# A change to a kernel

A Trainium2 kernel in raw Bass. Each change is traced through the code before it is run; then its result is given, and at the end why.

## The inputs

From the reference program:

~~~python
D_MODEL = 1024
BATCH = 1
SEQ = 1024
DEPTH = 2
CHUNK = 64
QBLOCK = 128
ROPE_THETA = 10000.0
EPS = 1e-6
MLA_HEADS = 8
MLA_Q_LORA = 384
MLA_KV_LORA = 256
MLA_NOPE = 64
MLA_ROPE = 32
MLA_V = 64
DSA_HEADS = 8
DSA_HEAD_DIM = 64
DSA_IDX_HEADS = 4
DSA_IDX_DIM = 64
DSA_TOPK_MAX = 256
SWA_HEADS = 8
SWA_KV_HEADS = 2
SWA_HEAD_DIM = 64
SWA_WINDOW = 128
SWA_WINDOW_CHUNKS = SWA_WINDOW // CHUNK
N_BRANCHES = 3
D_FF = 2048
CONV_WIDTH = 3
IN_SPLITS = (
    MLA_Q_LORA, MLA_KV_LORA, MLA_ROPE,
    DSA_HEADS * DSA_HEAD_DIM, DSA_HEAD_DIM, DSA_HEAD_DIM,
    DSA_IDX_HEADS * DSA_IDX_DIM, DSA_IDX_DIM, DSA_IDX_HEADS,
    SWA_HEADS * SWA_HEAD_DIM, SWA_KV_HEADS * SWA_HEAD_DIM, SWA_KV_HEADS * SWA_HEAD_DIM,
    N_BRANCHES * D_MODEL,
)
IN_WIDTH = sum(IN_SPLITS)
kernel_name = "hybrid_mla_dsa_swa_convffn_encoder"
_drawn_inputs = setup_inputs
def setup_inputs(seed: int = 0) -> dict:
    key = jax.random.key(seed)
    ks = jax.random.split(key, 24)
    L, D = DEPTH, D_MODEL
    def w(k, shape, fan_in):
        return jax.random.normal(k, shape, jnp.float32) * (fan_in ** -0.5)
    def gain(k, shape):
        return 1.0 + 0.05 * jax.random.normal(k, shape, jnp.float32)
    return {
        "x": jax.random.normal(ks[0], (BATCH, SEQ, D), jnp.float32),
        "attn_norm": gain(ks[1], (L, D)),
        "w_in": w(ks[2], (L, D, IN_WIDTH), D),
        "b_gate": 0.1 * jax.random.normal(ks[3], (L, N_BRANCHES * D), jnp.float32),
        "mla_q_norm": gain(ks[4], (L, MLA_Q_LORA)),
        "mla_w_uq": w(ks[5], (L, MLA_Q_LORA, MLA_HEADS * (MLA_NOPE + MLA_ROPE)), MLA_Q_LORA),
        "mla_kv_norm": gain(ks[6], (L, MLA_KV_LORA)),
        "mla_w_ukv": w(ks[7], (L, MLA_KV_LORA, MLA_HEADS * (MLA_NOPE + MLA_V)), MLA_KV_LORA),
        "swa_sinks": 0.5 * jax.random.normal(ks[8], (L, SWA_HEADS), jnp.float32),
        "w_branch_mla": w(ks[9], (L, MLA_HEADS * MLA_V, D), MLA_HEADS * MLA_V),
        "w_branch_dsa": w(ks[10], (L, DSA_HEADS * DSA_HEAD_DIM, D), DSA_HEADS * DSA_HEAD_DIM),
        "w_branch_swa": w(ks[11], (L, SWA_HEADS * SWA_HEAD_DIM, D), SWA_HEADS * SWA_HEAD_DIM),
        "w_out": w(ks[12], (L, D, D), D),
        "ffn_norm": gain(ks[13], (L, D)),
        "w_up": w(ks[14], (L, D, D_FF), D),
        "w_gate": w(ks[15], (L, D, D_FF), D),
        "conv_w": w(ks[16], (L, CONV_WIDTH, D_FF), CONV_WIDTH),
        "conv_b": 0.1 * jax.random.normal(ks[17], (L, D_FF), jnp.float32),
        "w_down": w(ks[18], (L, D_FF, D), D_FF),
        "final_norm": gain(ks[19], (D,)),
    }
def setup_inputs(seed=0):
    import zlib
    import numpy as np
    out = dict(_drawn_inputs(seed))
    spreads = {}
    factors = {'b_gate': 6.681, 'mla_q_norm': 8.0, 'mla_kv_norm': 7.002, 'swa_sinks': 8.0}
    for name, (base, spread) in spreads.items():
        noise = np.random.default_rng([zlib.crc32(name.encode()), seed]).standard_normal(out[name].shape)
        drawn = base * np.exp(spread * noise) if base else spread * noise
        out[name] = __import__('jax').numpy.asarray(drawn.astype(out[name].dtype))
    for name, factor in factors.items():
        out[name] = (out[name] * factor).astype(out[name].dtype)
    return out
~~~

## The kernel

This version passes the check below. Parts that the changes do not touch are left out, as marked.

~~~python
from contextlib import ExitStack
import concourse.bass as bass
from concourse import mybir
import numpy as np
F32 = mybir.dt.float32
F32R = mybir.dt.float32r
BF16 = mybir.dt.bfloat16
ALU = mybir.AluOpType
ACT = mybir.ActivationFunctionType
AX = mybir.AxisListType
P = 128
D = 1024
T = 1024
HALF = 512
DEPTH = 2
KD = D // P
NB = T // P
CHUNK = 64
FF = 2048
NF = FF // P
FG = 8
GROUPS = NF // FG
HEADS = 8
PAIRS = HEADS // 2
# ... lines 25 to 36 left out
MISC_ROPE, MISC_IW, MISC_V = 0, 32, 64
# ... lines 38 to 44 left out
NW = W_FFN + GROUPS * (2 * FG + KD)
# ... lines 46 to 53 left out
assert NW % 2 == 0 and ND % 2 == 0
S_AN, S_FN, S_BG, S_QN, S_KVN, S_CW, S_CB = 0, 8, 16, 40, 43, 45, 93
NS = S_CB + NF
IDX_BLOCKS = range(TOPK // P, NB)
# ... lines 58 to 66 stand in the diff
    with ExitStack() as ctx:
        def sem(name):
            return ctx.enter_context(nc.semaphore(name))
        def small(name, shape, dt=F32):
            return ctx.enter_context(nc.sbuf_tensor(name, shape, dt))
        ident = small("ident", [P, P])
        ones = small("ones", [P, P])
        masks_all = small("masks_all", [2, P + 2 * 256 + P], BF16)
        selr, masks = masks_all[:, 0:P], masks_all[:, P:]
        sm = small("sm", [P, NS])
# ... lines 77 to 83 stand in the diff
        def put(name, shape, dt, off):
            assert base + off + 4 * int(np.prod(shape[1:])) <= nc.sbuf_usable_end, name
            return nc.alloc_sbuf_tensor_at(name, shape, dt, offset=base + off)
        K = 1024
        TB = 0
        RING = TB + 16448
        RX = RING + 24 * K
        RH = RX + 32 * K
        RG = RH + 64 * K
# ... lines 93 to 107 left out
        xt = put("xt", [P, KD, T], F32, RX)
        bias = put("bias", [P, boff(NB)], F32, RX)
# ... lines 110 to 116 stand in the diff
        mlo = put("mlo", [P, KD, T], F32R, RH + 32 * K)
        chi = put("chi", [P, CQ, T], F32R, RH)
        craw = put("craw", [P, CQ, T], F32, RH + 12 * K)
        clo = put("clo", [P, CQ, T], F32R, RH + 12 * K)
        khi = put("khi", [P, CKV, T], F32R, RH + 24 * K)
        kraw = put("kraw", [P, CKV, T], F32, RH + 32 * K)
# ... lines 123 to 132 stand in the diff
        vraw = put("vraw", [P, T], F32, RH + 54 * K)
        csq = put("csq", [P, T], F32, RH + 54 * K)
        csum = put("csum", [P, T], F32, RH + 58 * K)
# ... lines 136 to 141 left out
        ohi = put("ohi", [P, PAIRS, T], F32R, RG + 32 * K)
        olo = put("olo", [P, PAIRS, T], F32R, RG + 48 * K)
# ... lines 144 to 148 left out
        dps = ctx.enter_context(nc.psum_tensor("dps", [P, 2, T], F32))
        tps = ctx.enter_context(nc.psum_tensor("tps", [P, T], F32))
        ops = ctx.enter_context(nc.psum_tensor("ops", [P, T], F32))
# ... lines 152 to 178 left out
        v_turned = sem("v_turned")
# ... lines 180 to 191 left out
        v_set = sem("v_set")
        v_done = sem("v_done")
        q_roped = sem("q_roped")
        logits = sem("logits")
        max_done = sem("max_done")
        exp_done = sem("exp_done")
# ... lines 198 to 206 stand in the diff
        merged = sem("merged")
        sum_high = sem("sum_high")
# ... lines 209 to 228 left out
        ffn_gelu = sem("ffn_gelu")
        ffn_high = sem("ffn_high")
# ... lines 231 to 247 stand in the diff
            eng.sem_inc(passed, 1)
        block = ctx.enter_context(nc.Block())
        @block.gpsimd
        def _(pool):
            total = DEPTH * NW
# ... lines 253 to 269 left out
        def _(sp):
# ... lines 271 to 278 left out
            def rotated(dst, src, s):
                for r in range(4):
                    o = r ^ 1
                    sp.dma_start(dst[32 * r:32 * r + 32], src[32 * o:32 * o + 32]).then_inc(s, 16)
            def queries(L, br, j, tile):
# ... lines 284 to 290 stand in the diff
                        if br == SWA:
                            sp.wait_ge(tile_free, L * ND + D_SWA + n + 1)
# ... lines 293 to 295 left out
            with sp.Fori(0, DEPTH) as L:
# ... lines 297 to 323 left out
                queries(L, SWA, 0, SQ_)
                with sp.Fori(1, PAIRS) as j:
# ... lines 326 to 339 stand in the diff
                queries(L, DSA, 0, DQ)
                with sp.Fori(1, PAIRS) as j:
# ... lines 342 to 348 stand in the diff
                    k = 2 * b + u
                    sp.wait_ge(out_scaled, k + 1)
# ... lines 351 to 355 left out
        def _(pe):
            pe.sem_inc(w_used, 1)
            def dense(w, u, wcol, kt, hi, lo, free, slot, ready=None, landed=True):
# ... lines 359 to 361 left out
                first = True
                for k in range(kt):
# ... lines 364 to 366 left out
                    for a, b in ((wh, hi), (wh, lo), (wl, hi)):
                        for h in range(2):
                            mm = pe.matmul(dps[:, slot, h * HALF:(h + 1) * HALF], a,
# ... lines 370 to 374 left out
                            first = False
# ... lines 376 to 378 left out
            def statistics(count, src, ps, waited):
                pe.wait_ge(waited[0], waited[1])
                for h in range(2):
                    mm = pe.matmul(ps[:, h * HALF:(h + 1) * HALF], ones[:], src[:, h * HALF:(h + 1) * HALF],
                                   start=True, stop=True)
# ... lines 384 to 457 stand in the diff
                        for e in range(2):
                            n = 2 * u + e
                            dense(L * NW + w0 + 2 * i + u, u, lambda k, e=e: slice((e * PAIRS + k) * P, (e * PAIRS + k + 1) * P),
                                  PAIRS, ohi, olo, L * ND + d0 + 4 * i + n + 1, n % 2, landed=(e == 0))
            pe.wait_ge(const_in, 48)
            pe.wait_ge(const_set, 3)
            with pe.Fori(0, DEPTH) as L:
# ... lines 465 to 478 left out
                for b in IDX_BLOCKS:
                    for h in range(4):
# ... lines 481 to 483 left out
                        nk = (b + 1) * P
                        for c in range(0, nk, HALF):
                            e = min(c + HALF, nk)
                            mm = pe.matmul(ips[s % 2][:, c:e], iq[r, h // 2, b * P:(b + 1) * P], iq[r, 2, c:e],
# ... lines 488 to 495 left out
                pe.wait_ge(v_done, 6 * L + 1)
                wait_apart(pe, k_roped, 2 * L + 1)
                halves = (slice(0, 64), slice(64, P))
# ... lines 499 to 505 stand in the diff
                wait_apart(pe, lat_low, 5 * (L + 1))
                with pe.Fori(0, PAIRS) as j:
                    w, d = wb + W_MLAP + 2 * j, db + D_MLAP + 4 * j
                    dense(w, 0, lambda k: slice(k * 256, k * 256 + P), CQ, chi, clo, d + 1, 0)
                    dense(w, 0, lambda k: slice(k * 256 + P, k * 256 + 2 * P), CQ, chi, clo, d + 2, 1, landed=False)
# ... lines 511 to 533 stand in the diff
                with pe.Fori(1, KD // 2) as i:
                    for u in range(2):
                        dense(wb + W_OUT + 2 * i + u, u, eighth, KD, mhi, mlo, db + D_OUT + 2 * i + u + 1, u)
                statistics(stat_done, xsum, tps, (summed, KD + 3 * KD * L + KD))
# ... lines 538 to 550 left out
        def _(act_):
# ... lines 552 to 554 left out
            def norm(L, q, g0):
                norm_scale(q, None)
                act_.wait_ge(small_in, 32 * (L + 1))
                for k in range(KD):
                    act_.wait_ge(scaled, KD * q + k + 1)
                    act_.activation(hhi[:, k, :], tt[:, k % 2, :], ACT.Copy, scale=sm[:, g0 + k:g0 + k + 1]).then_inc(norm_high, 1)
# ... lines 561 to 587 stand in the diff
                if k >= 2:
                    act_.wait_ge(summed, k - 1)
                squares(None, k, k % 2, k)
            with act_.Fori(0, DEPTH) as L:
# ... lines 592 to 600 left out
                for s in range(4 * NIDX):
                    nk = (IDX_BLOCKS[s // 4] + 1) * P
# ... lines 603 to 607 left out
                with act_.Fori(0, 3 * KD // 2) as i:
                    for u in range(2):
                        act_.wait_ge(tile_done, db + GATE + 2 * i + u + 1)
                        act_.wait_ge(stored[u], 16 * (NPROJ // 2) * L + 16 * (GATE // 2) + 16 * i + 16)
                        act_.activation(stage[:, u, :], dps[:, u, :], ACT.Sigmoid,
                                        bias=sm[:, bass.ds(S_BG + 2 * i + u, 1)]).then_inc(tile_free, 1)
# ... lines 614 to 628 left out
                with act_.Fori(0, PAIRS) as j:
                    d = db + D_MLAP + 4 * j
                    for h, q in enumerate((qb, qm1)):
                        act_.wait_ge(tile_done, d + h + 1)
                        act_.activation(q[0:64, :], dps[0:64, h, :], ACT.Copy, scale=MLA_SCALE).then_inc(mq_nope, 1)
                    act_.wait_ge(tile_done, d + 3)
                    act_.activation(kb[0:64, :], dps[0:64, 0, :], ACT.Copy).then_inc(mk_nope, 1)
# ... lines 636 to 642 stand in the diff
                    attention(L, DSA, j)
                for k in range(KD):
                    act_.wait_ge(merged, 2 + 2 * KD * (L + 1))
                    act_.activation(mhi[:, k, :], acc[:, k, :], ACT.Copy).then_inc(sum_high, 1)
# ... lines 647 to 656 left out
                with act_.Fori(0, GROUPS) as g:
                    dg = db + D_FFN + g * (2 * FG + KD)
                    wait_apart(act_, summed, KD + 3 * KD * L + KD + KD * g)
                    with act_.Fori(0, FG) as f:
# ... lines 661 to 664 left out
                        act_.activation(conv[:], dps[:, 0, :], ACT.Identity,
                                        bias=sm[:, bass.ds(S_CB + FG * g + f, 1)],
                                        scale=sm[:, bass.ds(S_CW + 2 * NF + FG * g + f, 1)]).then_inc(tile_free, 1)
# ... lines 668 to 675 left out
            for k in range(KD):
                act_.wait_ge(scaled, KD * 2 * DEPTH + k + 1)
                if k >= 2:
                    act_.wait_ge(out_saved[k % 2], 16 * (k // 2))
                act_.activation(stage[:, k % 2, :], tt[:, k % 2, :], ACT.Copy, scale=fn[:, k:k + 1]).then_inc(out_scaled, 1)
# ... lines 681 to 690 stand in the diff
            dve.tensor_copy(masks_all[:], mask32[:]).then_inc(const_set, 1)
            def rstd(q):
                dve.wait_ge(root_done, q + 1)
                dve.reciprocal(rt[:], rt[:]).then_inc(rstd_done, 1)
# ... lines 695 to 710 left out
            def add_square(n, slot):
                dve.wait_ge(squared, n + 1)
                if not (isinstance(n, int) and n == 0):
# ... lines 714 to 768 stand in the diff
                for t, tab in ((1, sinT), (0, cosT)):
                    dve.scalar_tensor_tensor(qs[:, t, :], qs[:, t, :], HEAD_SCALE, tab[:], ALU.mult,
                                             ALU.mult).then_inc(rope_mul, 1)
                dve.wait_ge(rope_mul, m + 2)
                dve.tensor_tensor(qb[:], qs[:, 0, :], qs[:, 1, :], ALU.add).then_inc(q_roped, 1)
            def rope_at(L, br):
                return L * 26 + 6 + (0 if br == SWA else 10) + 2
            def rope_keys(L, br, n):
                dve.wait_ge(k_in, 80 * (n + 1))
                dve.tensor_tensor(tmpo[:], tmpo[:], sinT[:], ALU.mult).then_inc(rope_mul, 1)
# ... lines 779 to 790 stand in the diff
                        n = 2 * i + u
# ... lines 792 to 805 left out
            with dve.Fori(0, DEPTH) as L:
# ... lines 807 to 810 left out
                for t in range(3):
                    dve.tensor_tensor(iqr[:, t, :], iqr[:, t, :], sinT[:], ALU.mult).then_inc(rope_mul, 1)
                    dve.tensor_tensor(iq[:, t, :], iq[:, t, :], cosT[:], ALU.mult).then_inc(rope_mul, 1)
# ... lines 814 to 820 stand in the diff
                s = 0
                for n, b in enumerate(IDX_BLOCKS):
                    nk = (b + 1) * P
# ... lines 824 to 845 left out
                first = boff(IDX_BLOCKS[0])
                dve.tensor_scalar(bias[:, first:boff(NB)], bias[:, first:boff(NB)], TAKEN, HIDDEN, ALU.not_equal,
                                  ALU.mult).then_inc(bias_done, 1)
                dve.memset(bias[:, 0:first], 0.0).then_inc(bias_done, 1)
                dve.wait_ge(bias_done, 4 * L + 2)
                for b in range(IDX_BLOCKS[0]):
                    dve.memset(bias[0:64, boff(b + 1) - CHUNK:boff(b + 1)], HIDDEN).then_inc(bias_done, 1)
# ... lines 853 to 868 stand in the diff
                merge(L, SWA, D_SWA)
                dve.wait_ge(tile_done, db + D_MLAP)
                for c, (raw, hi, lo, kt, g0, k0) in enumerate(((craw, chi, clo, CQ, S_QN, 0),
# ... lines 872 to 898 left out
                with dve.Fori(0, PAIRS) as j:
                    d = db + D_MLAP + 4 * j
                    for h, q in enumerate((qb, qm1)):
# ... lines 902 to 904 left out
                        dve.scalar_tensor_tensor(q[64:96, :], dps[64:96, h, :], MLA_SCALE, ropeM[64:96, :], ALU.mult,
                                                 ALU.mult).then_inc(mq_mul, 1)
                        dve.wait_ge(mq_mul, n + 1)
                        dve.scalar_tensor_tensor(rope_t[64:96, :], dps[96:128, h, :], MLA_SCALE, ropeM[96:128, :],
                                                 ALU.mult, ALU.mult).then_inc(tile_free, 1)
# ... lines 910 to 920 stand in the diff
                merge(L, DSA, D_DSA)
                for k in range(KD):
                    dve.wait_ge(sum_high, KD * L + k + 1)
                    dve.tensor_tensor(mlo[:, k, :], acc[:, k, :], mhi[:, k, :].bitcast(F32),
                                      ALU.subtract).then_inc(sum_low, 1)
# ... lines 926 to 968 left out
def _layout(inp):
    f = {k: np.ascontiguousarray(np.asarray(v, dtype=np.float32)) for k, v in inp.items()}
    arange = np.arange
    seg, at = {}, 0
# ... lines 973 to 978 left out
    cols = [seg["iq"], seg["ik"], seg["ik"], seg["kr"], seg["iw"], pad(28), seg["dv"], *twin(seg["sq"]), seg["sk"],
            seg["sv"], seg["cq"], seg["ckv"], seg["dk"], seg["dk"], *twin(seg["dq"]), seg["g"]]
    cols = np.concatenate(cols)
# ... lines 982 to 998 left out
        qcols = np.concatenate([np.concatenate([h * 96 + arange(96), h * 96 + swap]) for h in range(HEADS)])
# ... lines 1000 to 1005 left out
        wall.append(np.stack([padded(tq), padded(tkv)], axis=1).reshape(2 * PAIRS, P, 1024))
# ... lines 1007 to 1016 left out
    col = lambda a: a.reshape(-1, P).T
# ... lines 1018 to 1036 left out
    masks = np.zeros((2, 2 * 256 + P), np.float32)
    for first in range(2):
# ... lines 1039 to 1051 left out
def kernel(**inputs):
# ... lines 1053 to 1056 left out
    for name, a in _layout(inputs).items():
        arrays[f"in_{name}"] = a
        args.append(nc.dram_tensor(f"in_{name}", a.shape, mybir.dt.from_np(a.dtype), kind="ExternalInput").ap())
    args.append(nc.dram_tensor("out_t", (KD, P, T), F32, kind="ExternalOutput").ap())
# ... lines 1061 to 1064 left out
~~~

## The check

Each version is built for the chip and then run in the instruction-level simulator with its race detector on. The run must end, and the outputs must be finite and agree with the reference within bounds. A version can fail by a data race, a semaphore race, a deadlock, NaN or inf, wrong values, a read of memory that it has not written, or a refusal by the build. The simulator fills memory that was never written with NaN and refuses most reads of bytes that still belong to an earlier tile.

## Change 1, to the kernel above

~~~diff
--- before.py
+++ after.py
@@ -58,9 +58,14 @@
 NIDX = len(IDX_BLOCKS)
 SWA, MLA, DSA = 0, 1, 2
 GATE_OF = (2, 0, 1)
-UNITS = 2 * NB
+PIECES = 2 * NB
+TOGETHER = {SWA: ((0, 1, 2, 3), (4, 5, 6, 7)), MLA: ((7,), (6, 0), (5, 1), (4, 2), (3,))}
+TOGETHER[DSA] = TOGETHER[MLA]
+WINDOW = 256
 def boff(b):
     return P * b * (b + 1) // 2
+def width(br, blocks):
+    return sum(WINDOW if br == SWA else (b + 1) * P for b in blocks)
 def encoder_kernel(nc, x, wall, smalls, fnorm, sinks, tables, ident_h, masks_h, out):
     proj = nc.dram_tensor("proj_scratch", (NPROJ, P, T), F32).ap()
     xs = nc.dram_tensor("x_scratch", (P, KD, T), F32).ap()
@@ -77,7 +82,9 @@
         fn = small("fn", [P, KD])
         sk = small("sk", [1, 2 * HEADS])
         eps = small("eps", [P, 1])
-        nmax = small("nmax", [P, 4])
+        nmax = small("nmax", [P, 16])
+        psum_row = small("psum_row", [P, 16])
+        pinv = small("pinv", [P, 16])
         iw = small("iw", [P, NB, 4])
         m8 = small("m8", [P, NIDX, 8])
         base = (nc.sbuf_base + 63) // 64 * 64
@@ -110,7 +117,6 @@
         qb = put("qb", [P, T], F32, RX + 18 * K)
         kb = put("kb", [P, T], F32, RX + 22 * K)
         tmpo = put("tmpo", [P, T], F32, RX + 26 * K)
-        rec = put("rec", [P, HALF], F32, RX + 30 * K)
         hhi = put("hhi", [P, KD, T], F32R, RH)
         hlo = put("hlo", [P, KD, T], F32R, RH + 32 * K)
         mhi = put("mhi", [P, KD, T], F32R, RH)
@@ -123,10 +129,9 @@
         klo = put("klo", [P, CKV, T], F32R, RH + 32 * K)
         qs = put("qs", [P, 2, T], F32, RH)
         msc = put("msc", [P, 2, T], F32, RH + 24 * K)
-        v = put("v", [P, NB, 192], F32, RH + 40 * K)
+        v = put("v", [P, NB, P], F32, RH + 40 * K)
         pr = put("pr", [P, 2, T], F32, RH + 46 * K)
-        pw = put("pw", [P, 2, 256], F32, RH + 46 * K)
-        vprev = put("vprev", [P, NB, 192], F32, RH + 48 * K)
+        vprev = put("vprev", [P, NB, P], F32, RH + 24 * K)
         gs = put("gs", [P, 2, T], F32, RH + 46 * K)
         pt = put("pt", [P, 2, T], F32, RH + 54 * K)
         rope_t = put("rope_t", [P, T], F32, RH + 54 * K)
@@ -198,9 +203,9 @@
         turned = sem("turned")
         turned_a = sem("turned_a")
         turned_b = sem("turned_b")
+        row_recip = sem("row_recip")
+        prob_scaled = sem("prob_scaled")
         out_half = sem("out_half")
-        recip = sem("recip")
-        out_norm = sem("out_norm")
         out_high = sem("out_high")
         out_low = sem("out_low")
         gate_in = [sem("gate_in0"), sem("gate_in1")]
@@ -231,17 +236,32 @@
         ffn_low = sem("ffn_low")
         out_scaled = sem("out_scaled")
         out_saved = [sem("out_saved0"), sem("out_saved1")]
-        def unit_at(L, br, j=0):
-            return L * (3 * PAIRS * UNITS) + br * PAIRS * UNITS + j * UNITS
-        def pair_at(L, br, j=0):
-            return L * (3 * PAIRS) + br * PAIRS + j
+        def counted(per_pair):
+            total = PAIRS * sum(per_pair)
+            def at(L, br, j=0):
+                return L * total + PAIRS * sum(per_pair[:br]) + j * per_pair[br]
+            return at
+        unit_at = counted([2 * len(TOGETHER[br]) for br in (SWA, MLA, DSA)])
+        wide_at = counted([2 * sum(width(br, u) > HALF for u in TOGETHER[br]) for br in (SWA, MLA, DSA)])
+        max_at = counted([2 * len(TOGETHER[SWA]), PIECES, PIECES])
+        piece_at = counted([PIECES] * 3)
+        half_at = counted([2] * 3)
+        def units(br):
+            n, piece, out = 0, 0, []
+            for hd in range(2):
+                for blocks in TOGETHER[br]:
+                    col, placed = 0, []
+                    for b in blocks:
+                        placed.append((b, col))
+                        col += WINDOW if br == SWA else (b + 1) * P
+                    out.append((n, hd, placed, piece))
+                    n, piece = n + 1, piece + len(blocks)
+            return out
+        def half_order(br):
+            return (0, 1) if br == SWA else (1, 0)
         def sink_col(L, j, hd):
             h = j + 4 * hd
             return sk[0:1, bass.ds(2 * h, 2)]
-        def half_at(L, br, j=0):
-            return L * (3 * PAIRS * 4) + br * PAIRS * 4 + j * 4
-        def turned_b_at(L, br, j=0):
-            return L * (2 * PAIRS * 8) + (br - 1) * PAIRS * 8 + j * 8
         passed = sem("passed")
         def wait_apart(eng, s, value):
             eng.wait_ge(s, value)
@@ -284,7 +304,7 @@
                 sp.dma_start(qs[:, 0, :], proj[tile + j]).then_inc(q_in, 16)
                 rotated(qs[:, 1, :], proj[tile + j], q_in)
             def gates(L, br):
-                wait_apart(sp, out_half, half_at(L, br) + 4 * PAIRS)
+                wait_apart(sp, turned, unit_at(L, br, PAIRS))
                 with sp.Fori(0, KD // 2) as b:
                     for u in range(2):
                         n = 2 * b + u
@@ -326,14 +346,14 @@
                     sp.wait_ge(q_roped, 2 * PAIRS * L + j)
                     queries(L, SWA, j, SQ_)
                 gates(L, SWA)
-                sp.wait_ge(out_low, pair_at(L, SWA) + PAIRS + 1)
+                sp.wait_ge(out_low, half_at(L, SWA, PAIRS) + 2)
                 sp.dma_start(craw[:], proj[LQ:LQ + CQ].rearrange("t p n -> p t n")).then_inc(lat_in, 16)
                 sp.dma_start(kraw[:], proj[LKV:LKV + CKV].rearrange("t p n -> p t n")).then_inc(lat_in, 16)
                 sp.dma_start(kr[0:32], proj[MISC, 0:32]).then_inc(lat_in, 16)
                 sp.dma_start(kr[32:48], proj[MISC, 16:32]).then_inc(lat_in, 16)
                 sp.dma_start(kr[48:64], proj[MISC, 0:16]).then_inc(lat_in, 16)
                 gates(L, MLA)
-                sp.wait_ge(out_low, pair_at(L, MLA) + PAIRS + 1)
+                sp.wait_ge(out_low, half_at(L, MLA, PAIRS) + 2)
                 sp.dma_start(kb[:], proj[DK]).then_inc(k_in, 16)
                 rotated(tmpo, proj[DK], k_in)
                 sp.dma_start(vraw[:], proj[MISC]).then_inc(v_in, 16)
@@ -342,7 +362,7 @@
                     sp.wait_ge(q_roped, 2 * PAIRS * L + PAIRS + j)
                     queries(L, DSA, j, DQ)
                 gates(L, DSA)
-                sp.wait_ge(out_low, pair_at(L, DSA) + PAIRS + 1)
+                sp.wait_ge(out_low, half_at(L, DSA, PAIRS) + 2)
                 sp.dma_start(xt[:], xs).then_inc(x_in, 16)
             with sp.Fori(0, KD // 2) as b:
                 for u in range(2):
@@ -384,74 +404,85 @@
                 mm.then_inc(count, 1)
             def turn_values(src):
                 for t in range(NB):
-                    mm = pe.transpose(ops[:, t * P:(t + 1) * P], src[:, t * P:(t + 1) * P], ident[:])
+                    mm = pe.transpose(tps[:, t * P:(t + 1) * P], src[:, t * P:(t + 1) * P], ident[:])
                 mm.then_inc(v_turned, 1)
             def attention(L, br, j, q_of, k_of):
-                u0 = unit_at(L, br, j)
-                def qk(n):
-                    hd, b = n // NB, n % NB
+                work = units(br)
+                n0, p0 = unit_at(L, br, j), piece_at(L, br, j)
+                def qk(unit):
+                    n, hd, placed, piece = unit
                     s = dps[:, n % 2, :]
                     q, k = q_of(hd), k_of(hd)
-                    qcols = q[:, b * P:(b + 1) * P]
                     if n >= 2:
+                        before = work[n - 2]
                         if br == DSA:
-                            pe.wait_ge(max_done, u0 + n - 1)
+                            pe.wait_ge(max_done, max_at(L, br, j) + before[3] + len(before[2]))
                         else:
-                            pe.wait_ge(exp_done, u0 + n - 1)
-                    if br == SWA:
-                        first = 256 if b == 0 else 0
-                        pe.matmul(s[:, 0:256], selr, masks[:, first:first + 256], start=True, stop=False,
-                                  skip_group_check=True)
-                        col = sink_col(L, j, hd)
-                        pe.matmul(s[:, 64:66], ones[0:1, :], col, start=False, stop=False, skip_group_check=True)
-                        if b:
-                            pe.matmul(s[:, 0:64], qcols, k[:, b * P - 64:b * P], start=False, stop=False,
+                            pe.wait_ge(exp_done, p0 + before[3] + len(before[2]))
+                    for b, o in placed:
+                        qcols = q[:, b * P:(b + 1) * P]
+                        if br == SWA:
+                            first = WINDOW if b == 0 else 0
+                            pe.matmul(s[:, o:o + WINDOW], selr, masks[:, first:first + WINDOW], start=True,
+                                      stop=False, skip_group_check=True)
+                            pe.matmul(s[:, o + 64:o + 66], ones[0:1, :], sink_col(L, j, hd), start=False, stop=False,
                                       skip_group_check=True)
-                        mm = pe.matmul(s[:, 128:256], qcols, k[:, b * P:(b + 1) * P], start=False, stop=True,
-                                       skip_group_check=True)
-                    else:
-                        nk = (b + 1) * P
-                        for c in range(0, nk, HALF):
-                            e = min(c + HALF, nk)
-                            mm = pe.matmul(s[:, c:e], qcols, k[:, c:e], start=True,
-                                           stop=True)
-                        if br == MLA:
-                            mm = pe.matmul(s[:, nk - P:nk], selr, masks[:, 512:512 + P], start=False, stop=True,
-                                           skip_group_check=True)
+                            if b:
+                                pe.matmul(s[:, o:o + 64], qcols, k[:, b * P - 64:b * P], start=False, stop=False,
+                                          skip_group_check=True)
+                            mm = pe.matmul(s[:, o + P:o + WINDOW], qcols, k[:, b * P:(b + 1) * P], start=False,
+                                           stop=True, skip_group_check=True)
+                        else:
+                            end = o + (b + 1) * P
+                            c = o
+                            while c < end:
+                                e = min((c // HALF + 1) * HALF, end)
+                                mm = pe.matmul(s[:, c:e], qcols, k[:, c - o:e - o], start=True, stop=True)
+                                c = e
+                            if br == MLA:
+                                mm = pe.matmul(s[:, end - P:end], selr, masks[:, 512:512 + P], start=False,
+                                               stop=True, skip_group_check=True)
                     mm.then_inc(logits, 1)
-                def turn(n):
-                    b = n % NB
-                    pe.wait_ge(exp_done, u0 + n + 1)
-                    tiles = 2 if br == SWA else b + 1
-                    src = pw[:, n % 2, :] if br == SWA else pr[:, n % 2, :]
-                    for t in range(tiles):
-                        mm = pe.transpose(tps[:, t * P:(t + 1) * P], src[:, t * P:(t + 1) * P], ident[:])
+                def turn(unit):
+                    n, hd, placed, piece = unit
+                    pe.wait_ge(prob_scaled, p0 + piece + len(placed))
+                    for t in range(width(br, [b for b, _ in placed]) // P):
+                        mm = pe.transpose(tps[:, t * P:(t + 1) * P], pr[:, n % 2, t * P:(t + 1) * P], ident[:])
                     mm.then_inc(turned, 1)
-                def pv(n):
-                    hd, b = n // NB, n % NB
-                    pe.wait_ge(turned_a, u0 + n + 1)
-                    if br != SWA and b >= 4:
-                        pe.wait_ge(turned_b, turned_b_at(L, br, j) + hd * 4 + b - 4 + 1)
-                    if b % 4 == 0:
-                        pe.wait_ge(out_norm, half_at(L, br, j) + 2 * hd + b // 4 + 1)
-                    w = slice(0, P) if hd == 0 else slice(64, 192)
-                    o = ops[:, b * P:(b + 1) * P]
-                    if br == SWA:
-                        pe.matmul(o, vprev[:, b, w], pt[:, n % 2, 0:P], start=True, stop=False)
-                        mm = pe.matmul(o, v[:, b, w], pt[:, n % 2, P:2 * P], start=False, stop=True)
-                    else:
-                        for t in range(b + 1):
-                            mm = pe.matmul(o, v[:, t, w], pt[:, n % 2, t * P:(t + 1) * P],
-                                           start=(t == 0), stop=(t == b))
-                    if b % 4 == 3:
-                        mm.then_inc(out_half, 1)
-                qk(0)
-                qk(1)
-                for n in range(UNITS):
-                    turn(n)
-                    if n + 2 < UNITS:
-                        qk(n + 2)
-                    pv(n)
+                def pv(unit):
+                    n, hd, placed, piece = unit
+                    pe.wait_ge(turned_a, n0 + n + 1)
+                    wide = sum(width(br, [b for b, _ in w[2]]) > HALF for w in work[:n + 1])
+                    if width(br, [b for b, _ in placed]) > HALF:
+                        pe.wait_ge(turned_b, wide_at(L, br, j) + wide)
+                    for b, o in placed:
+                        half = b // 4
+                        if first_use[half] == (n, b):
+                            pe.wait_ge(out_low, half_at(L, br, j) + 1 + half_order(br).index(half))
+                        vcol = slice(0, 64) if br == DSA else slice(64 * hd, 64 * hd + 64)
+                        out_ = ops[64 * hd:64 * hd + 64, b * P:(b + 1) * P]
+                        if br == SWA:
+                            pe.matmul(out_, vprev[:, b, vcol], pt[:, n % 2, o:o + P], start=True, stop=False)
+                            mm = pe.matmul(out_, v[:, b, vcol], pt[:, n % 2, o + P:o + 2 * P], start=False, stop=True)
+                        else:
+                            for t in range(b + 1):
+                                mm = pe.matmul(out_, v[:, t, vcol], pt[:, n % 2, o + t * P:o + (t + 1) * P],
+                                               start=(t == 0), stop=(t == b))
+                        if last_use[half] == (n, b):
+                            mm.then_inc(out_half, 1)
+                first_use, last_use = {}, {}
+                for n, hd, placed, piece in work:
+                    for b, o in placed:
+                        first_use.setdefault(b // 4, (n, b))
+                        last_use[b // 4] = (n, b)
+                assert all(first_use[h][0] < len(work) // 2 for h in first_use)
+                qk(work[0])
+                qk(work[1])
+                for n, unit in enumerate(work):
+                    turn(unit)
+                    if n + 2 < len(work):
+                        qk(work[n + 2])
+                    pv(unit)
             def merge(L, br, w0, d0):
                 with pe.Fori(0, KD // 4) as i:
                     for u in range(2):
@@ -499,7 +530,7 @@
                 with pe.Fori(0, PAIRS) as j:
                     pe.wait_ge(q_roped, 2 * PAIRS * L + j + 1)
                     attention(L, SWA, j, lambda h: qb[halves[h], :], lambda h: kb[halves[h], :])
-                wait_apart(pe, out_low, pair_at(L, SWA) + PAIRS + 1)
+                wait_apart(pe, out_low, half_at(L, SWA, PAIRS) + 2)
                 merge(L, SWA, W_SWA, D_SWA)
                 for i, (src, kt) in enumerate(((csum, CQ), (csum, CKV))):
                     statistics(lat_stat, src, tps, (lat_sum, 5 * L + (CQ if i == 0 else CQ + CKV)))
@@ -511,23 +542,21 @@
                     dense(w + 1, 1, lambda k: slice(k * 256, k * 256 + P), CKV, khi, klo, d + 3, 0)
                     dense(w + 1, 1, lambda k: slice(k * 256 + P, k * 256 + 2 * P), CKV, khi, klo, d + 4, 1, landed=False)
                     pe.wait_ge(tile_free, d + 4 + 2)
-                    pe.wait_ge(out_norm, half_at(L, MLA, j) + 2)
                     turn_values(tmpo)
                     pe.wait_ge(v_done, 6 * L + 2 + j)
                     pe.wait_ge(mq_rope, 8 * L + 2 * j + 2)
                     attention(L, MLA, j, lambda h: (qb, qm1)[h][0:96, :], lambda h: (kb, km1)[h][0:96, :])
-                wait_apart(pe, out_low, pair_at(L, MLA) + PAIRS + 1)
+                wait_apart(pe, out_low, half_at(L, MLA, PAIRS) + 2)
                 merge(L, MLA, W_MLA, D_MLA)
                 pe.wait_ge(tile_free, db + D_DSA + 2)
                 pe.wait_ge(v_in, 32 * L + 32)
-                pe.wait_ge(out_norm, half_at(L, DSA) + 2)
                 turn_values(vraw)
                 pe.wait_ge(v_done, 6 * L + 6)
                 wait_apart(pe, k_roped, 2 * L + 2)
                 with pe.Fori(0, PAIRS) as j:
                     pe.wait_ge(q_roped, 2 * PAIRS * L + PAIRS + j + 1)
                     attention(L, DSA, j, lambda h: qb[halves[h], :], lambda h: kb[halves[h], :])
-                wait_apart(pe, out_low, pair_at(L, DSA) + PAIRS + 1)
+                wait_apart(pe, out_low, half_at(L, DSA, PAIRS) + 2)
                 merge(L, DSA, W_DSA, D_DSA)
                 dense(wb + W_OUT, 0, eighth, KD, mhi, mlo, db + D_OUT + 1, 0, ready=(sum_low, KD * L))
                 dense(wb + W_OUT + 1, 1, eighth, KD, mhi, mlo, db + D_OUT + 2, 1)
@@ -561,27 +590,31 @@
             def squares(first, k, slot, n):
                 act_.activation(sqx[:, slot, :], xt[:, k, :], ACT.Square).then_inc(squared, 1)
             def attention(L, br, j):
-                u0 = unit_at(L, br, j)
-                def expo(n):
-                    b = n % NB
-                    act_.wait_ge(max_done, u0 + n + 1)
-                    nk = 256 if br == SWA else (b + 1) * P
-                    if br == DSA:
-                        act_.activation(pr[:, n % 2, 0:nk], msc[:, n % 2, 0:nk], ACT.Exp, bias=nmax[:, n % 4:n % 4 + 1],
-                                        scale=-1.0).then_inc(exp_done, 1)
-                    else:
-                        dst = pw if br == SWA else pr
-                        act_.activation(dst[:, n % 2, 0:nk], dps[:, n % 2, 0:nk], ACT.Exp,
-                                        bias=nmax[:, n % 4:n % 4 + 1]).then_inc(exp_done, 1)
-                expo(0)
-                for n in range(UNITS):
-                    if n + 1 < UNITS:
-                        expo(n + 1)
-                    act_.wait_ge(turned, u0 + n + 1)
-                    nk = 256 if br == SWA else min((n % NB + 1) * P, HALF)
-                    act_.activation(pt[:, n % 2, 0:nk], tps[:, 0:nk], ACT.Copy).then_inc(turned_a, 1)
-                act_.wait_ge(out_norm, half_at(L, br, j) + 4 + 2)
-                act_.activation(ohi[:, bass.ds(j, 1), :].rearrange("p a n -> p (a n)"), tmpo[:], ACT.Copy).then_inc(out_high, 1)
+                work = units(br)
+                n0, p0, m0 = unit_at(L, br, j), piece_at(L, br, j), max_at(L, br, j)
+                def expo(unit):
+                    n, hd, placed, piece = unit
+                    for i, (b, o) in enumerate(placed):
+                        nk = WINDOW if br == SWA else (b + 1) * P
+                        c = 4 * (n % 4) + i
+                        if i == 0 or br != SWA:
+                            act_.wait_ge(max_done, m0 + (n if br == SWA else piece + i) + 1)
+                        src, scale = (msc, -1.0) if br == DSA else (dps, 1.0)
+                        act_.activation(pr[:, n % 2, o:o + nk], src[:, n % 2, o:o + nk], ACT.Exp,
+                                        bias=nmax[:, c:c + 1], scale=scale,
+                                        accum_out=psum_row[:, c:c + 1]).then_inc(exp_done, 1)
+                expo(work[0])
+                for n, unit in enumerate(work):
+                    if n + 1 < len(work):
+                        expo(work[n + 1])
+                    act_.wait_ge(turned, n0 + n + 1)
+                    w = min(width(br, [b for b, _ in unit[2]]), HALF)
+                    act_.activation(pt[:, n % 2, 0:w], tps[:, 0:w], ACT.Copy).then_inc(turned_a, 1)
+                for i, half in enumerate(half_order(br)):
+                    act_.wait_ge(out_half, half_at(L, br, j) + i + 1)
+                    c = slice(half * HALF, (half + 1) * HALF)
+                    act_.activation(ohi[:, bass.ds(j, 1), c].rearrange("p a n -> p (a n)"), ops[:, c],
+                                    ACT.Copy).then_inc(out_high, 1)
             act_.wait_ge(const_set, 3)
             act_.wait_ge(x_in, 16)
             for k in range(KD):
@@ -636,7 +669,6 @@
                     act_.wait_ge(mq_rope, 8 * L + 2 * j + 2)
                     act_.activation(km1[0:64, :], dps[64:128, 0, :], ACT.Copy).then_inc(tile_free, 1)
                     act_.wait_ge(tile_done, d + 4)
-                    act_.wait_ge(out_low, pair_at(L, MLA, j) + 1)
                     act_.activation(tmpo[:], dps[:, 1, :], ACT.Copy).then_inc(tile_free, 1)
                     attention(L, MLA, j)
                 with act_.Fori(0, PAIRS) as j:
@@ -681,10 +713,9 @@
         @block.vector
         def _(dve):
             dve.sem_inc(tile_free, 2)
-            dve.sem_inc(out_norm, 2)
             dve.sem_inc(ffn_low, 1)
             dve.sem_inc(merged, 2)
-            dve.sem_inc(out_low, 1)
+            dve.sem_inc(out_low, 2)
             dve.memset(ones[:], 1.0).then_inc(const_set, 1)
             dve.memset(eps[:], EPS).then_inc(const_set, 1)
             dve.wait_ge(const_in, 48)
@@ -714,55 +745,60 @@
                     dve.wait_ge(summed, n)
                 dve.tensor_tensor(xsum[:], xsum[:], sqx[:, slot, :], ALU.add).then_inc(summed, 1)
             def attention(L, br, j):
-                u0, h0, t0 = unit_at(L, br, j), half_at(L, br, j), None
-                def top(n):
-                    b = n % NB
-                    (wait_apart(dve, logits, u0 + n + 1) if br == DSA else dve.wait_ge(logits, u0 + n + 1))
-                    nk = 256 if br == SWA else (b + 1) * P
+                work = units(br)
+                n0, p0, m0 = unit_at(L, br, j), piece_at(L, br, j), max_at(L, br, j)
+                def top(unit):
+                    n, hd, placed, piece = unit
+                    c = 4 * (n % 4)
+                    if br == SWA:
+                        dve.wait_ge(logits, n0 + n + 1)
+                        dve.tensor_reduce(nmax[:, c:c + 4], dps[:, n % 2, :].rearrange("p (b k) -> p b k", k=WINDOW),
+                                          AX.X, ALU.max, negate=True).then_inc(max_done, 1)
+                        return
                     if br == DSA:
+                        wait_apart(dve, logits, n0 + n + 1)
                         if n >= 2:
-                            wait_apart(dve, exp_done, u0 + n - 1)
-                        dve.tensor_tensor_reduce(out=msc[:, n % 2, 0:nk], in0=dps[:, n % 2, 0:nk],
-                                                 in1=bias[:, boff(b):boff(b) + nk], scale=-1.0, scalar=3e38,
-                                                 op0=ALU.add, op1=ALU.min,
-                                                 accum_out=nmax[:, n % 4:n % 4 + 1]).then_inc(max_done, 1)
+                            wait_apart(dve, exp_done, p0 + work[n - 2][3] + len(work[n - 2][2]))
                     else:
-                        dve.tensor_reduce(nmax[:, n % 4:n % 4 + 1], dps[:, n % 2, 0:nk], AX.X, ALU.max,
-                                          negate=True).then_inc(max_done, 1)
-                def evacuate(n):
-                    b = n % NB
-                    if br == SWA or b < 4:
-                        return
-                    dve.wait_ge(turned, u0 + n + 1)
-                    dve.tensor_copy(pt[:, n % 2, HALF:(b + 1) * P], tps[:, HALF:(b + 1) * P]).then_inc(turned_b, 1)
-                def normalise(n):
-                    hd, b = n // NB, n % NB
-                    if b % 4 != 3:
-                        return
-                    if n == 3:
-                        dve.wait_ge(out_low, pair_at(L, br, j) + 1)
-                    i = 2 * hd + b // 4
-                    c = slice(HALF * (b // 4), HALF * (b // 4) + HALF)
-                    o, s = (slice(0, 64), slice(64, P)) if hd == 0 else (slice(64, P), slice(0, 64))
-                    dve.wait_ge(out_half, h0 + i + 1)
-                    dve.wait_ge(out_norm, h0 + i + 2)
-                    dve.reciprocal(rec[o, :], ops[s, c]).then_inc(recip, 1)
-                    dve.wait_ge(recip, h0 + i + 1)
-                    dve.tensor_tensor(tmpo[o, c], ops[o, c], rec[o, :], ALU.mult).then_inc(out_norm, 1)
-                top(0)
-                top(1)
-                for n in range(UNITS):
-                    evacuate(n)
-                    if n + 2 < UNITS:
-                        top(n + 2)
-                    if n >= 1:
-                        normalise(n - 1)
-                normalise(UNITS - 1)
-                pj = pair_at(L, br, j)
-                dve.wait_ge(out_high, pj + 1)
-                dve.tensor_tensor(olo[:, bass.ds(j, 1), :].rearrange("p a n -> p (a n)"), tmpo[:],
-                                  ohi[:, bass.ds(j, 1), :].rearrange("p a n -> p (a n)").bitcast(F32),
-                                  ALU.subtract).then_inc(out_low, 1)
+                        dve.wait_ge(logits, n0 + n + 1)
+                    for i, (b, o) in enumerate(placed):
+                        nk = (b + 1) * P
+                        if br == DSA:
+                            dve.tensor_tensor_reduce(out=msc[:, n % 2, o:o + nk], in0=dps[:, n % 2, o:o + nk],
+                                                     in1=bias[:, boff(b):boff(b) + nk], scale=-1.0, scalar=3e38,
+                                                     op0=ALU.add, op1=ALU.min,
+                                                     accum_out=nmax[:, c + i:c + i + 1]).then_inc(max_done, 1)
+                        else:
+                            dve.tensor_reduce(nmax[:, c + i:c + i + 1], dps[:, n % 2, o:o + nk], AX.X, ALU.max,
+                                              negate=True).then_inc(max_done, 1)
+                def divide(unit):
+                    n, hd, placed, piece = unit
+                    c = 4 * (n % 4)
+                    dve.wait_ge(exp_done, p0 + piece + len(placed))
+                    dve.reciprocal(pinv[:, c:c + len(placed)], psum_row[:, c:c + len(placed)]).then_inc(row_recip, 1)
+                    dve.wait_ge(row_recip, n0 + n + 1)
+                    for i, (b, o) in enumerate(placed):
+                        nk = WINDOW if br == SWA else (b + 1) * P
+                        dve.tensor_scalar(pr[:, n % 2, o:o + nk], pr[:, n % 2, o:o + nk], pinv[:, c + i:c + i + 1],
+                                          None, ALU.mult).then_inc(prob_scaled, 1)
+                def evacuate(unit):
+                    n, hd, placed, piece = unit
+                    w = width(br, [b for b, _ in placed])
+                    if w > HALF:
+                        dve.wait_ge(turned, n0 + n + 1)
+                        dve.tensor_copy(pt[:, n % 2, HALF:w], tps[:, HALF:w]).then_inc(turned_b, 1)
+                top(work[0])
+                for n, unit in enumerate(work):
+                    if n + 1 < len(work):
+                        top(work[n + 1])
+                    divide(unit)
+                    evacuate(unit)
+                for i, half in enumerate(half_order(br)):
+                    dve.wait_ge(out_high, half_at(L, br, j) + i + 1)
+                    c = slice(half * HALF, (half + 1) * HALF)
+                    hi = ohi[:, bass.ds(j, 1), c].rearrange("p a n -> p (a n)").bitcast(F32)
+                    dve.tensor_tensor(olo[:, bass.ds(j, 1), c].rearrange("p a n -> p (a n)"), ops[:, c], hi,
+                                      ALU.subtract).then_inc(out_low, 1)
             def rope_queries(L, br, j, n):
                 dve.wait_ge(q_in, 80 * (n + 1))
                 m = rope_at(L, br) + 2 * j
@@ -779,12 +815,10 @@
                 dve.tensor_tensor(kb[:], kb[:], cosT[:], ALU.mult).then_inc(rope_mul, 1)
                 dve.wait_ge(rope_mul, rope_at(L, br))
                 dve.tensor_tensor(kb[:], kb[:], tmpo[:], ALU.add).then_inc(k_roped, 1)
-            def place_values(ps, a, b, last, n):
-                dve.wait_ge(v_turned, last)
-                ps8 = ps[:].rearrange("p (t c) -> p t c", c=P)
-                dve.tensor_copy(v[:, :, 0:64], ps8[:, :, a:a + 64]).then_inc(v_set, 1)
-                dve.wait_ge(v_set, n)
-                dve.tensor_copy(v[:, :, 128:192], ps8[:, :, b:b + 64]).then_inc(v_done, 1)
+            def place_values(col, cols, turned_):
+                dve.wait_ge(v_turned, turned_)
+                ps8 = tps[:].rearrange("p (t c) -> p t c", c=P)
+                dve.tensor_copy(v[:, :, 0:cols], ps8[:, :, col:col + cols]).then_inc(v_done, 1)
             def merge(L, br, d0):
                 with dve.Fori(0, KD // 2) as i:
                     for u in range(2):
@@ -814,7 +848,7 @@
                     dve.wait_ge(rope_mul, L * 26 + 2 * t + 2)
                     dve.tensor_tensor(iq[:, t, :], iq[:, t, :], iqr[:, t, :], ALU.add).then_inc(idx_rope, 1)
                 dve.wait_ge(v_turned, 7 * L + 1)
-                dve.tensor_scalar(iw[:], ops[:].rearrange("p (t c) -> p t c", c=P)[:, :, MISC_IW:MISC_IW + 4],
+                dve.tensor_scalar(iw[:], tps[:].rearrange("p (t c) -> p t c", c=P)[:, :, MISC_IW:MISC_IW + 4],
                                   IDX_SCALE, None, ALU.mult).then_inc(iw_done, 1)
                 dve.wait_ge(iw_done, L + 1)
                 dve.wait_ge(x_saved, 16 * (L + 1))
@@ -853,16 +887,13 @@
                 dve.wait_ge(bias_done, 4 * L + 4)
                 rope_keys(L, SWA, 2 * L)
                 dve.wait_ge(tile_done, db + NPROJ)
-                dve.memset(v[:, :, 64:128], 1.0).then_inc(v_set, 1)
                 dve.memset(vprev[:], 0.0).then_inc(v_set, 1)
-                dve.wait_ge(v_set, 11 * L + 2)
-                dve.memset(vprev[:, :, 64:128], 1.0).then_inc(v_set, 1)
+                dve.wait_ge(v_set, 2 * L + 1)
                 dve.wait_ge(v_turned, 7 * L + 2)
-                ps8 = ops[:].rearrange("p (t c) -> p t c", c=P)
-                for c0, c1 in ((0, 0), (128, 64)):
-                    dve.tensor_copy(vprev[0:64, 1:NB, c0:c0 + 64], ps8[64:128, 0:NB - 1, c1:c1 + 64]).then_inc(v_set, 1)
-                dve.wait_ge(v_set, 11 * L + 5)
-                place_values(ops, 0, 64, 7 * L + 2, 11 * L + 6)
+                ps8 = tps[:].rearrange("p (t c) -> p t c", c=P)
+                dve.tensor_copy(vprev[0:64, 1:NB, :], ps8[64:128, 0:NB - 1, :]).then_inc(v_set, 1)
+                dve.wait_ge(v_set, 2 * L + 2)
+                place_values(0, P, 7 * L + 2)
                 with dve.Fori(0, PAIRS) as j:
                     rope_queries(L, SWA, j, 2 * PAIRS * L + j)
                     attention(L, SWA, j)
@@ -910,11 +941,11 @@
                         dve.wait_ge(tile_free, 2 + d + h + 1)
                         dve.tensor_tensor(q[64:96, :], q[64:96, :], rope_t[64:96, :], ALU.add).then_inc(mq_rope, 1)
                         dve.wait_ge(mq_rope, n + 1)
-                    place_values(ops, 0, 64, 7 * L + 3 + j, 11 * L + 7 + j)
+                    place_values(0, P, 7 * L + 3 + j)
                     attention(L, MLA, j)
                 merge(L, MLA, D_MLA)
                 rope_keys(L, DSA, 2 * L + 1)
-                place_values(ops, MISC_V, MISC_V, 7 * L + 7, 11 * L + 11)
+                place_values(MISC_V, 64, 7 * L + 7)
                 with dve.Fori(0, PAIRS) as j:
                     rope_queries(L, DSA, j, 2 * PAIRS * L + PAIRS + j)
                     attention(L, DSA, j)
~~~

### Trace

1. The hunks, in order.
   - Constants: `TOGETHER` packs blocks into units. SWA has 2 units per head and MLA/DSA have 5.
   - Small tensors: `nmax` grows to 16 columns; `psum_row` and `pinv` are new.
   - Buffers: `rec` and `pw` go, `v` shrinks to [P,8,128], and `vprev` moves to RH+24K.
   - Semaphores: `row_recip` and `prob_scaled` come; `recip` and `out_norm` go; the counting helpers are new.
   - SP: gates wait on `turned`, latent and key loads on `out_low`.
   - PE: value transposes go to `tps`; qk, turn and pv are per unit; pv writes 64 partitions of `ops`.
   - ACT: exp gains `accum_out`, and `ohi` is copied straight from `ops`.
   - DVE: row maxima, `divide`, `evacuate`, and the low-part subtraction from `ops`; `out_low` starts at 2. `place_values` and `iw` read `tps`.

2. Counts. Units per pair are 4, 10, 10; pieces 16 each; max increments 4, 16, 16; halves 2. Unit widths for MLA are 1024 (7), 896+128 (6,0), 768+256 (5,1), 640+384 (4,2) and 512 (3). So 8 wide units per pair, and 4 for SWA. `logits` and `turned` rise once per unit, `exp_done` and `prob_scaled` once per block: these match the helpers.

3. Does a matmul cross a bank? For (4,2), b=4 gives [0:512],[512:640] and b=2 gives [640:1024]; `e = min((c // HALF + 1) * HALF, end)` splits at 512. The mask on [896:1024] follows the matmul that set those bits. A later `start=True` in the same bank clears bits but not finished data, as the Trainium skill's PSUM page states. SWA blocks sit at 0, 256, 512, 768, each finished before the next start. The sums hold.

4. Is the denominator the same? Formerly ones columns summed all 256 probabilities, sink column included. `accum_out=psum_row` now sums the same columns. `vprev` rows 64 to 127 stay zero from the memset, so the sink adds no value. Head hd lands on partitions 64*hd, as `tmpo[o, c]` had it.

5. Values. SWA copies 128 columns to `v`; MLA the same; DSA copies 64 and uses `slice(0, 64)`. `v_set` rises twice a layer (2L+1, 2L+2) and `v_done` six times (1+4+1). Each read column has a writer.

6. Can PE overwrite `tps` while it is read? The last pv of a pair waits `turned_a`, and each wide unit `turned_b`, so MLA's next `turn_values` follows those reads. DVE's `v_done` precedes the first `turn`. The index stage's `ips` and its wait for `iw` stand in omitted lines; no verdict rests on them.

7. Is `ops` guarded? `out_low` begins at 2. In MLA, half 1 is first used at (0,7), half 0 at (1,0), and they end at (8,4), then (9,3), matching `half_order` (1,0). The waits `half_at + 1` and `+ 2` mean the previous pair's first and second half have been subtracted. For L=0, MLA, j=0 the values are 9 and 10; after SWA the counter is 2+8=10. ACT and DVE work on different halves, hence different banks.

8. Deadlock? PE issues qk(0), qk(1), then turn(0), which needs divide(0); DVE does top(0), top(1), divide(0), evacuate(0). Then qk(2) needs exp of unit 0 (or its max in DSA), already reached, and top(2) needs logits of unit 2, which follows turn(0). ACT's expo(n+1) needs top(n+1), placed before divide(n). Last trip: n=9 issues no qk or top. No cycle.

9. SBUF reuse. `pr` slot n%2 is rewritten by expo(n+2) only after ACT waited for `turned` of n. `gs` (RH+46K to 54K) overlaps `pr` but not the new `vprev` (24K to 28K), so `turned` at the end of the branch is enough. `vprev` meets `hhi`, but its memset waits `tile_done, db + NPROJ`. `khi` comes after SWA's `out_low`. `tmpo` is no longer an attention buffer, and ACT's write for pair j+1 waits a `tile_done` that PE raises after transposing pair j. Growth of small tensors is 176 bytes per partition.

10. Do two engines touch one PSUM bank during `tps` evacuation? ACT takes [0:512], DVE [512:w]: separate banks. And dps? In SWA one reduce covers the unit before any exp. In DSA exp reads `msc` in SBUF. In MLA, however, the unit is reduced per block: `dve.tensor_reduce(nmax[:, c + i:c + i + 1], dps[:, n % 2, o:o + nk], ...)` with `.then_inc(max_done, 1)` each, and ACT waits only `m0 + (... piece + i) + 1`.

11. Run unit 1 of MLA, (6,0), slot 1. DVE reduces [0:896]; `max_done` becomes m0+2. DVE goes on at once to [896:1024], bank 1 of the slot. ACT's exp for b=6 waits for exactly m0+2, then reads [0:896], including [512:896] in that bank on all partitions. Is there a wait holding either back? DVE's loop over `placed` has none, and ACT's next wait, m0+3, precedes only the second exp. So nothing orders the exp's read against the second reduce. Units (5,1) and (4,2) repeat it: bank 1 is shared at [512:768] with [768:1024], and [512:640] with [640:1024].

12. Does it matter that both are reads of disjoint columns? The Trainium skill's PSUM page says colliding accesses of two engines to one bank and quadrant raise PSUM_COLLISION, ScalarE read with VectorE read included, disjoint columns included, with wrong data for readers. The old kernel reduced a whole slot before its exp, so this is new. Overlap needs ACT to be free when `max_done` rises, which is possible rather than certain.

13. Operands: the subtraction takes one PSUM input, `pinv` is a [P,1] scalar, and a 64-column output at partition 64 is a legal column tile. Merging the size-1 dimension of `ohi[:, ds(j,1), c]` should be harmless.

14. Weighing. Counts, values and waits otherwise close. The one finding is the unordered MLA exp and second reduce on one dps bank. The forecast is a PSUM bank conflict; the main doubt is whether the detector treats two reads of disjoint columns as a conflict.

Verdict before the run: it fails with a data race (chance of passing: 46 in 100).

### Result

The version failed with a data race.

~~~text
PsumBankConflict: PSUM bank conflict (core 0): Activation READ(dps) and the earlier DVE READ(dps) both use PSUM bank 3, partitions 0-31, and nothing orders them: the earlier instruction is DVE instruction #636 and engine Activation is only synchronized with DVE instructions through #635.
Prior Instruction I-4725 : DVE TensorReduce out=[dt.float32@nmax_set+5:[[16, 128], [1, 1]]] in=[dt.float32@dps_set+1920:[[2048, 128], [1, 128]]] op=AluOpType.max axis=AxisListType.X negate=True  update:S[max_done]++1
Current Instruction I-3543 : ACT Activation wait:S[max_done]>=R[Activation_tmp_3540] out=[dt.float32@pr_81_set+1024:[[2048, 128], [1, 896]], dt.float32@psum_row_set+4:[[16, 128], [1, 1]]] in=[dt.float32@dps_set+1024:[[2048, 128], [1, 896]], dt.float32@nmax_set+4:[[16, 128], [1, 1]], 1, 0] func=ActivationFunctionType.Exp  update:S[exp_done]++1
~~~

## Trying a fix

Steps 10 and 11 found this fault: DVE #636 (I-4725) is unit 1's second maximum at 1920 = 1024 + 896, ACT's I-3543 is its first exp over 896 columns, and ACT is synchronized through #635 only. MLA's exps need the whole unit's maxima; DSA's read `msc`.

~~~diff
--- before.py
+++ after.py
@@ -598,6 +598,7 @@
                         nk = WINDOW if br == SWA else (b + 1) * P
                         c = 4 * (n % 4) + i
-                        if i == 0 or br != SWA:
-                            act_.wait_ge(max_done, m0 + (n if br == SWA else piece + i) + 1)
+                        if i == 0 or br == DSA:
+                            seen = {SWA: n + 1, MLA: piece + len(placed), DSA: piece + i + 1}[br]
+                            act_.wait_ge(max_done, m0 + seen)
                         src, scale = (msc, -1.0) if br == DSA else (dps, 1.0)
                         act_.activation(pr[:, n % 2, o:o + nk], src[:, n % 2, o:o + nk], ACT.Exp,
~~~

For unit (6,0) ACT now waits for m0+3, after both reductions; (5,1) and (4,2) are covered alike. MLA's `top` waits only for `logits`, so no cycle arises, and the counts stay unchanged. SWA and DSA keep their waits. The remaining risk is a later fault in MLA's handover, DSA or the second layer, where the stopped run did not reach and some lines are left out. Chance of passing: 77 in 100.

The patched version passed the check.

The patched version passes, which confirms that no wait deadlocks and that nothing the stopped run hid fails; it was not run on a chip. The patch cures the fault: in all three packed MLA units the first exp shares bank 1 of the slot with the second reduction, so the added order is needed. It gives up only their overlap. SWA and DSA keep their wait targets, and the printed lines show no other place to mend.

## Why change 1 failed

The deciding rule is in the Trainium skill's PSUM page and is enforced by the simulator: two engines on one bank and quadrant collide, read against read and disjoint columns included. The earlier kernel had one reduction per unit, and its exp waited for it.

A chip would be harmed when the two overlap: the page reports an error status and wrong data for colliding ScalarE and VectorE reads.

The trace in hindsight. Steps 10 and 11 decided it and hold: step 11 named the unit, the slot and the bank. The counts of steps 2, 7 and 9 hold when recounted: 4, 10 and 10 units, 16 pieces, 8 wide units per MLA pair, `out_low` waits of 9 and 10 against 2+8, and 176 bytes of growth.

Step 14's doubt, whether reads of disjoint columns count as a conflict, is settled: the detector objects. Step 6 left the index stage's `ips` and the wait for `iw` to omitted lines, and step 13's "should be harmless" was a guess; the patched version keeps both unchanged and passes, so the simulator accepts them, which says nothing about the chip.

To carry over. When one reduction over a PSUM slot is split into several that each raise the semaphore, check that every access by another engine to that slot is ordered against each of the reductions that touches the same bank and quadrant, even if both only read disjoint columns.
